# A change to a kernel

A Trainium2 kernel in raw Bass. Each change is traced through the code before it is run; then its result is given, and at the end why.

## The inputs

From the reference program:

~~~python
D_MODEL = 1024
BATCH = 1
SEQ = 512
DEPTH = 1
CHUNK = 64
Q_BLOCK = 128
ROPE_THETA = 500000.0
NORM_EPS = 1e-6
A_HEADS = 8
A_HEAD_DIM = 64
IDX_HEADS = 8
IDX_DIM = 64
TOPK_KEYS = 256
B_HEADS = 4
B_QK_DIM = 64
B_V_DIM = 2 * B_QK_DIM
ROT_DIM = A_HEAD_DIM // 4
N_EXPERTS = 32
TOP_EXPERTS = 4
D_EXPERT = 1024
SWIGLU_LIMIT = 7.0
SWIGLU_ALPHA = 1.702
MOE_BLOCK = 128
SPLITS = (A_HEADS * A_HEAD_DIM,
          A_HEAD_DIM,
          A_HEAD_DIM,
          IDX_HEADS * IDX_DIM,
          IDX_DIM,
          IDX_HEADS,
          B_HEADS * 2 * B_QK_DIM,
          B_HEADS * 2 * B_QK_DIM,
          B_HEADS * B_V_DIM)
D_IN = sum(SPLITS)
SPLIT_OFFSETS = np.cumsum(SPLITS)[:-1].tolist()
D_MIX = A_HEADS * A_HEAD_DIM + B_HEADS * B_V_DIM
kernel_name = 'hybrid_dsa_diffattn_moe_block'
_drawn_inputs = setup_inputs
def setup_inputs(seed: int = 0) -> dict:
    key = jax.random.key(seed)
    ks = jax.random.split(key, 24)
    f32 = jnp.float32
    L = DEPTH
    nrm = lambda k, shape, scale: jax.random.normal(k, shape, f32) * scale
    gain = lambda k, shape: 1.0 + 0.02 * jax.random.normal(k, shape, f32)
    x = jax.random.normal(ks[0], (BATCH, SEQ, D_MODEL), f32)
    offsets = jax.random.randint(ks[1], (BATCH, 1), 0, 4096) * CHUNK
    positions = (offsets + jnp.arange(SEQ)[None, :]).astype(jnp.int32)
    return {
        'x': x,
        'positions': positions,
        'g_attn': gain(ks[2], (L, D_MODEL)),
        'w_in': nrm(ks[3], (L, D_MODEL, D_IN), D_MODEL ** -0.5),
        'g_qa': gain(ks[4], (L, A_HEAD_DIM)),
        'g_ka': gain(ks[5], (L, A_HEAD_DIM)),
        'g_idx_k': gain(ks[6], (L, IDX_DIM)),
        'lambda_q1': nrm(ks[7], (L, B_QK_DIM), 0.1),
        'lambda_k1': nrm(ks[8], (L, B_QK_DIM), 0.1),
        'lambda_q2': nrm(ks[9], (L, B_QK_DIM), 0.1),
        'lambda_k2': nrm(ks[10], (L, B_QK_DIM), 0.1),
        'g_qb': gain(ks[11], (L, B_QK_DIM)),
        'g_kb': gain(ks[12], (L, B_QK_DIM)),
        'g_subln': gain(ks[13], (L, B_V_DIM)),
        'w_o': nrm(ks[14], (L, D_MIX, D_MODEL), D_MIX ** -0.5),
        'g_ffn': gain(ks[15], (L, D_MODEL)),
        'w_router': nrm(ks[16], (L, D_MODEL, N_EXPERTS), D_MODEL ** -0.5),
        'b_router': nrm(ks[17], (L, N_EXPERTS), 0.01),
        'w_gu': nrm(ks[18], (L, N_EXPERTS, D_MODEL, 2 * D_EXPERT), D_MODEL ** -0.5),
        'b_gu': nrm(ks[19], (L, N_EXPERTS, 2 * D_EXPERT), 0.02),
        'w_down': nrm(ks[20], (L, N_EXPERTS, D_EXPERT, D_MODEL), D_EXPERT ** -0.5),
        'b_down': nrm(ks[21], (L, N_EXPERTS, D_MODEL), 0.02),
    }
def setup_inputs(seed=0):
    import zlib
    import numpy as np
    out = dict(_drawn_inputs(seed))
    spreads = {}
    factors = {'g_qa': 4.275,
     'g_ka': 6.712,
     'lambda_k2': 12.84,
     'b_gu': 5.723,
     'b_down': 6.583,
     'b_router': 3.193,
     'g_kb': 2.79}
    for name, (base, spread) in spreads.items():
        noise = np.random.default_rng([zlib.crc32(name.encode()), seed]).standard_normal(out[name].shape)
        drawn = base * np.exp(spread * noise) if base else spread * noise
        out[name] = __import__('jax').numpy.asarray(drawn.astype(out[name].dtype))
    for name, factor in factors.items():
        out[name] = (out[name] * factor).astype(out[name].dtype)
    return out
~~~

## The kernel

This version passes the check below. Parts that the changes do not touch are left out, as marked.

~~~python
import math
from contextlib import ExitStack
import numpy as np
import concourse.bass as bass
from concourse import mybir
ALU = mybir.AluOpType
ACT = mybir.ActivationFunctionType
AX = mybir.AxisListType
F32 = mybir.dt.float32
F32R = mybir.dt.float32r
BF16 = mybir.dt.bfloat16
I32 = mybir.dt.int32
U32 = mybir.dt.uint32
P = 128
SEQ, D = 512, 1024
T = SEQ // P
KD = D // P
# ... lines 18 to 20 left out
HA, HI, HB, HD = 8, 8, 4, 64
# ... lines 22 to 24 left out
E, TOPE, DE = 32, 4, 1024
LIMIT, ALPHA = 7.0, 1.702
LAM_INIT = 0.8 - 0.6 * math.exp(0.0)
FAR = 2 ** 14
# ... lines 29 to 40 left out
WIDTH = [sum(n for _, n in c[1]) for c in CHUNKS] + [512, 512]
ITEMS = [(c, t) for c in range(len(CHUNKS)) for t in range(T) if not (CHUNKS[c][0] == "iq" and t == 0)]
# ... lines 43 to 133 left out
    for st in PLAN:
        if st[0] in kinds:
# ... lines 136 to 146 left out
SCORE = number(("iscore", "score"))
PROD = number(("turn_p",))
HEADED = [u for u in range(len(ITEMS)) if has_heads(u)]
NORMED = [u for u in HEADED if CHUNKS[ITEMS[u][0]][0] != "iq"]
N_TOPK_SCORES = HI * (T - 1)
NG, ND = KD, KD // 2
# ... lines 153 to 160 stand in the diff
          w_gu, b_gu, w_down, b_down, out):
    with ExitStack() as ctx:
        at = {"free": 16512}
        def place(name, shape, dt, offset=None):
            size = int(np.prod(shape[1:])) * mybir.dt.size(dt)
            size = -(-size // 32) * 32
            if offset is None:
                offset = at["free"]
                at["free"] += size
            return nc.alloc_sbuf_tensor_at(name, shape, dt, offset=offset).ap()
        def sem(name):
            return ctx.enter_context(nc.semaphore(name))
        base = at["free"]
        W0 = place("W0", [P, 2, KD, 512], F32R)
        QA = place("QA", [P, HA, SEQ], F32R)
        W1 = place("W1", [P, 2, KD, 512], F32R)
        HT = place("HT", [P, 2, KD, SEQ], F32R)
        QB = place("QB", [P, 2 * HB, SEQ], F32R)
# ... lines 179 to 181 left out
        VB = place("VB", [P, T, 512], F32)
        VA = place("VA", [P, T, HD], F32)
# ... lines 184 to 192 left out
        IQ = QB
# ... lines 194 to 203 left out
        whl = place("whl", [P, HL, 2, 2048], F32R, offset=base + 49152)
# ... lines 205 to 212 stand in the diff
        xg1 = place("xg1", [P, D], F32, offset=o_qb + 45056)
        ysb = place("ysb", [P, D], F32, offset=o_qb + 50176)
        xg0 = place("xg0", [P, D], F32, offset=o_qb + 54272)
# ... lines 216 to 223 stand in the diff
        gden = place("gden", [P, T, E], F32, offset=o_qb + 62464)
        kef = place("kef", [P, T, E], F32, offset=o_qb + 62976)
        ident = place("ident", [P, P], F32)
# ... lines 227 to 263 left out
        iota = place("iota", [P, P], F32)
# ... lines 265 to 281 stand in the diff
        GU, DN, TP = 0, 4, 6
# ... lines 283 to 315 left out
        score_ps = sem("score_ps")
# ... lines 317 to 332 left out
        x1_root = sem("x1_root")
# ... lines 334 to 341 left out
        rank_ps = sem("rank_ps")
# ... lines 343 to 348 stand in the diff
        chunk_hi = sem("chunk_hi")
        chunk_lo = sem("chunk_lo")
        chunk_used = sem("chunk_used")
        slots_ok = sem("slots_ok")
        pick_ok = sem("pick_ok")
        idx_ps = sem("idx_ps")
        idx_ok = sem("idx_ok")
        gates_ok = sem("gates_ok")
        gate_ps = sem("gate_ps")
# ... lines 358 to 365 stand in the diff
        xT_hi = sem("xT_hi")
# ... lines 367 to 375 left out
        yrow_ok = sem("yrow_ok")
        scattered = sem("scattered")
        round_step = sem("round_step")
        def rows_of(t):
            return slice(t * P, (t + 1) * P)
# ... lines 381 to 396 left out
        def split_w_lo(eng, m):
# ... lines 398 to 400 left out
            eng.tensor_tensor(b[:, 1], piece(m), b[:, 0].bitcast(F32), ALU.subtract).then_inc(w_lo, 1)
# ... lines 402 to 424 left out
        def wait_raw(eng, u):
            v = u - 4
            if v >= 0 and has_heads(v):
                eng.wait_ge(heads_lo, HEADED.index(v) + 1)
        def wait_stack(eng, u):
            k = HEADED.index(u)
            last = k - 1 if is_key(u) or (k and is_key(HEADED[k - 1])) else k - 2
# ... lines 432 to 434 left out
        def turned_heads(u, j):
            t = ITEMS[u][1]
            cols = rows_of(t)
# ... lines 438 to 444 left out
            dst = {"iq": IQ, "aq": QA, "bq": QB}[name]
# ... lines 446 to 471 left out
        def is0(r):
            return isinstance(r, int) and r == 0
        def after(eng, s, value):
            if not (isinstance(value, int) and value <= 0):
                eng.wait_ge(s, value)
# ... lines 477 to 488 left out
        def chunk_src(e, c):
            if c < NG:
                return w_gu[0, e, c * P:(c + 1) * P, :]
            return w_down[0, e].rearrange("(q j p) n -> q p j n", q=ND, j=2)[c - NG]
        def slot_ps(j):
            return ps[:, DN + j if j < 2 else TP + 1, 0:1]
        def gates_ps(j):
            return ps[:, DN + j if j < 2 else TP, 0:3]
        def a_of(e):
# ... lines 498 to 503 stand in the diff
            after(eng, chunk_lo, PER_ROUND * r + n - RAW + 1)
            eng.dma_start(w if c < NG else w.rearrange("p (j n) -> p j n", j=2), chunk_src(e, c)) \
               .then_inc(landed[n % RAW], 16)
        def split_hi(act, r, e, c):
# ... lines 508 to 510 left out
            act.activation(whl[:, n % HL, 0, :], wraw[n % RAW], ACT.Copy).then_inc(chunk_hi, 1)
        def split_lo(eng, r, e, c):
            n = chunk_no(e, c)
            eng.wait_ge(chunk_hi, done(r, e, c))
            eng.tensor_tensor(whl[:, n % HL, 1, :], wraw[n % RAW], whl[:, n % HL, 0, :].bitcast(F32),
                              ALU.subtract).then_inc(chunk_lo, 1)
# ... lines 517 to 525 left out
        def _(sp):
            for t in range(T):
                sp.dma_start(xs[:, t, :], x[0, rows_of(t), :]).then_inc(x_in[t], 16)
            for m in range(4 * (WO + 2)):
                c, q = m // 4, m % 4
                if m >= 4:
                    sp.wait_ge(w_lo, m - 3)
# ... lines 533 to 539 left out
                if m == 3:
                    for dst, row in small:
                        sp.dma_start(dst, row, allow_slow_non_contiguous=True).then_inc(small_in, 16)
            sp.wait_ge(values_ok, HB + HA)
            sp.dma_start(GF, bc(g_ffn)).then_inc(gf_in, 16)
            sp.wait_ge(w_lo, 4 * (WO + 2))
            for t in range(T):
                if t >= 1:
                    sp.wait_ge(logit_ps, t)
                if t == T - 1:
                    sp.wait_ge(score_ps, SCORE["all"])
                    for h in range(2):
                        sp.dma_start(bg_raw[E * h:E * h + E, 0:2 * DE], b_gu[0]).then_inc(bg_in, 16)
                        sp.dma_start(bg_raw[E * h:E * h + E, 2 * DE:3 * DE], b_down[0]).then_inc(bg_in, 16)
                sp.dma_start(xres, x[0, rows_of(t), :]).then_inc(xres_in, 16)
# ... lines 555 to 557 left out
                sp.wait_ge(x1_ok, t + 1)
                sp.dma_start(out[0, rows_of(t), :], x1).then_inc(rows_out, 16)
                sp.wait_ge(h2_ok, t + 1)
                sp.dma_start(hd[rows_of(t), :], h2).then_inc(rows_out, 16)
            for c in range(6, NG):
                load_chunk(sp, 0, 0, c)
            def stream(r):
                for e, c in chunks():
                    if not is0(r) or chunk_no(e, c) >= RAW:
# ... lines 567 to 573 stand in the diff
            def link(ins):
                steps[0] += 1
                ins.then_inc(pool_step, 1)
                pool.wait_ge(pool_step, steps[0])
            link(pool.memset(ident, 0.0))
            link(pool.affine_select(out=ident, in_=ident, compare_op=ALU.not_equal, fill=1.0, base=0,
# ... lines 580 to 587 left out
            link(pool.affine_select(out=tri, in_=ones, compare_op=ALU.is_gt, fill=0.0, base=0,
                                    pattern=[[1, P]], channel_multiplier=-1))
# ... lines 590 to 598 stand in the diff
            link(pool.affine_select(out=pick, in_=pick, compare_op=ALU.not_equal, fill=1.0, base=-E,
                                    pattern=[[-1, E + 1]], channel_multiplier=1))
# ... lines 601 to 603 left out
            for st in PLAN:
# ... lines 605 to 608 left out
                elif st[0] == "norm" and st[1] in NORMED:
                    u = st[1]
                    _, view = heads_of(u)
                    pool.wait_ge(scaled, NORMED.index(u) + 1)
# ... lines 613 to 624 left out
                elif st[0] == "mix_norm":
                    pool.wait_ge(yroot, st[1] + 1)
                    link(pool.tensor_tensor(yB, yB, rstd[:, 4, 0:HB].unsqueeze(2)
# ... lines 628 to 633 stand in the diff
            pool.wait_ge(logit_ok, T)
            pool.memset(xg[0], 0.0).then_inc(xg_clear, 1)
# ... lines 636 to 638 left out
            def gather(r, j):
                pool.wait_ge(idx_ok, E * r + j + 1)
                after(pool, xT_ps, 2 * E * r + 2 * max(j - 1, 0))
                if not is0(r):
                    pool.tensor_tensor(passed[:, j:j + 1], zero, zero, ALU.add).then_inc(passed_ok, 1)
# ... lines 644 to 667 stand in the diff
        def _(act):
            act.dma_start(gcol, g_attn[0].rearrange("(k p) -> p k", p=P), allow_slow_non_contiguous=True) \
# ... lines 670 to 676 left out
            for st in PLAN:
# ... lines 678 to 700 left out
                elif kind == "proj":
# ... lines 702 to 705 left out
                    dst = raw[:, u % 4, 0:n] if has_heads(u) else VB[:, ITEMS[u][1], :]
# ... lines 707 to 710 left out
                elif kind == "split_heads":
# ... lines 712 to 720 left out
                    else:
                        act.activation(stk[:, k % 2, 0:n, 0:HD], view, ACT.Copy).then_inc(heads_hi, 1)
                elif kind == "turn_heads":
                    u = st[1]
                    if name_of(u) == "bq":
                        act.wait_ge(score_ps, N_TOPK_SCORES)
                    if name_of(u) == "bk":
                        act.wait_ge(projected, ITEM_NO[(WO - 2, T - 1)] + 1)
                    for j in range(turns_in(st)):
                        g = TURN[st] + j
                        act.wait_ge(turned, g + 1)
                        dst = turned_heads(u, j)[1]
# ... lines 733 to 735 left out
                        act.activation(dst, src, ACT.Copy).then_inc(turn_read[g % 2], 1)
                elif kind == "iscore":
                    v, w = SCORE[st], keys_of(st[1])
                    act.wait_ge(score_ps, v + 1)
# ... lines 740 to 787 left out
                elif kind == "turn_y":
                    t = st[1]
                    for j in range(2):
# ... lines 791 to 794 left out
                        act.activation(yT[:, 0, 4 * j:4 * j + 4, :],
                                       tbank(g).rearrange("p (k n) -> p k n", k=4), ACT.Copy) \
                           .then_inc(hi_ok, 1)
                elif kind == "setup":
                    act.wait_ge(angles, 1)
                    act.activation(sinr[:, :, HALF:ROT], ang, ACT.Sin).then_inc(sines, 1)
                    act.activation(cosr[:, :, 0:HALF], cyc, ACT.Sin).then_inc(sines, 1)
# ... lines 802 to 807 stand in the diff
                    act.wait_ge(acc_ps, T)
# ... lines 809 to 813 left out
                elif kind == "turn_x1":
# ... lines 815 to 820 left out
                    act.activation(x1T[:, 4 * j:4 * j + 4, :], tbank(g + j)
                                   .rearrange("p (k n) -> p k n", k=4), ACT.Copy).then_inc(turn_read[0], 1)
# ... lines 823 to 825 left out
            def slots(r, j):
                after(act, gate_ps, E * r + j - 1)
                after(act, slots_ok, E * r + j)
                for t in range(T):
                    ins = act.activation(ohd[:, t, :], iota, ACT.Abs, bias=rank[:, t, j:j + 1], scale=-1.0)
                ins.then_inc(ohd_ok, 1)
                act.wait_ge(ohd_ok, (E - 2) * r + j - 1)
# ... lines 833 to 842 stand in the diff
                    act.wait_ge(xT_ps, 2 * E * r + 2 * j + b + 1)
                    act.activation(xT[:, 0, 4 * b:4 * b + 4, :],
                                   ps[:, TP + b, :].rearrange("p (k n) -> p k n", k=4), ACT.Copy) \
                       .then_inc(xT_hi, 1)
            def turn_a_hi(r, e):
                if e == E - 1:
                    act.wait_ge(chunk_used, done(r, e, NG - 1))
# ... lines 850 to 856 left out
            def sigmoid(r, e):
                act.wait_ge(chunk_used, done(r, e, NG - 1))
                after(act, act_ok, E * r + e)
                act.activation(acts[:, 0, :].rearrange("p (a n) -> p a n", a=2), ps[:, GU:GU + 2, :], ACT.Sigmoid,
                               scale=ALPHA).then_inc(sig_ok, 1)
# ... lines 862 to 879 stand in the diff
                        pick_gu(r, 1)
                for c in range(LEAD):
# ... lines 882 to 884 left out
                for i in range(1, E):
                    for c in range(LEAD if i == 1 else 0, NG):
# ... lines 887 to 892 left out
                            slots(r, i + 2)
# ... lines 894 to 908 stand in the diff
                split_hi(act, r, E - 1, NG + 2)
                y_rows(r, E - 2)
                split_hi(act, r, E - 1, NG + 3)
# ... lines 912 to 915 left out
        def _(dve):
            steps = [0]
            def link(ins):
                steps[0] += 1
                ins.then_inc(dve_step, 1)
                dve.wait_ge(dve_step, steps[0])
            dve.wait_ge(x_sum, T)
            dve.tensor_scalar(ss[:, 4, 0:T], ss[:, 3, 0:T], 1.0 / D, EPS, ALU.mult, ALU.add).then_inc(x_mean, 1)
            for st in PLAN:
                kind = st[0]
                if kind == "turn_h":
                    k, g = st[1], TURN[st]
                    dve.wait_ge(hi_ok, SPLIT[st] + 1)
                    dve.scalar_tensor_tensor(out=HT[:, 1, k, :], in0=tbank(g), scalar=gcol[:, k:k + 1],
                                             in1=HT[:, 0, k, :].bitcast(F32), op0=ALU.mult,
                                             op1=ALU.subtract).then_inc(turn_read[g % 2], 1)
# ... lines 932 to 935 left out
                elif kind == "sums":
# ... lines 937 to 943 left out
                    if u in NORMED:
# ... lines 945 to 952 left out
                        dve.tensor_scalar(ss[:, k % 4, 0:n], ss[:, k % 4, 0:n], 1.0 / HD, EPS, ALU.mult,
                                          ALU.add).then_inc(summed, 1)
# ... lines 955 to 961 left out
                elif kind == "rope":
# ... lines 963 to 965 left out
                    if u in NORMED:
                        dve.wait_ge(gained, NORMED.index(u) + 1)
# ... lines 968 to 978 left out
                elif kind == "split_heads":
# ... lines 980 to 983 left out
                    if is_key(u):
                        for half_ in range(2):
                            cols = slice(half_ * HD, (half_ + 1) * HD)
# ... lines 987 to 993 left out
                elif kind == "iscore":
                    _, t, h = st
                    v, w = SCORE[st], keys_of(t)
                    dst = work[:, t - 1, 0:w]
# ... lines 998 to 1018 left out
                elif kind == "score":
                    n, v = st[1], SCORE[st]
                    t, j = n // 16, n % 16
                    dve.wait_ge(score_ps, v + 1)
# ... lines 1023 to 1038 left out
                elif kind == "mix_b":
# ... lines 1040 to 1042 left out
                    dve.tensor_scalar(ss[:, 4, 0:HB], ss[:, 4, 0:HB], 1.0 / (2 * HD), EPS, ALU.mult,
                                      ALU.add).then_inc(yss, 1)
# ... lines 1045 to 1060 left out
                elif kind == "setup":
# ... lines 1062 to 1074 left out
                    dve.tensor_scalar(cyc, cyc, -1.0, math.pi / 2, ALU.mult, ALU.add).then_inc(angles, 1)
                    link(dve.tensor_tensor(lamv[:, 0:2, :], lamv[:, 0:2, :], lamv[:, 2:4, :], ALU.mult))
                    dve.tensor_reduce(lams[:, 2:4], lamv[:, 0:2, :], AX.X, ALU.add).then_inc(lam_in, 1)
# ... lines 1078 to 1085 left out
                    dve.wait_ge(gfcol_in, 16)
                    dve.tensor_tensor(wrt, wrt, gfcol.unsqueeze(2).to_broadcast([P, KD, E]), ALU.mult) \
# ... lines 1088 to 1094 stand in the diff
                                      ALU.subtract).then_inc(bg_ok, 1)
                elif kind == "post":
# ... lines 1097 to 1101 left out
                    dve.tensor_tensor(x1.rearrange("p (a n) -> p a n", a=2), ps[:, ACC:ACC + 2, :],
                                      xres.rearrange("p (a n) -> p a n", a=2), ALU.add).then_inc(x1_ok, 1)
# ... lines 1104 to 1108 left out
                elif kind == "post_norm":
                    t = st[1]
                    dve.wait_ge(x1_root, t + 1)
# ... lines 1112 to 1115 left out
                elif kind == "turn_x1":
                    g = TURN[st]
                    j = 1 if g % 2 == 0 else 0
                    dve.wait_ge(turned, g + j + 1)
                    dve.tensor_copy(x1T[:, 4 * j:4 * j + 4, :], tbank(g + j)
# ... lines 1121 to 1128 stand in the diff
                    dve.wait_ge(logit_ok, t + 1)
                    link(dve.max(top8[:, t, :], lg[:, t, :]))
                    link(dve.max_index(idx8[:, t, :], top8[:, t, :], lg[:, t, :]))
                    link(dve.tensor_copy(idxf[:, t, :], idx8[:, t, 0:TOPE]))
                    link(dve.tensor_tensor(one_t, iota[:, 0:E].unsqueeze(1).to_broadcast([P, TOPE, E]),
# ... lines 1134 to 1137 left out
            dve.tensor_tensor(gate, top8[:, :, 0:TOPE], top8[:, :, 0:1].to_broadcast([P, T, TOPE]),
                              ALU.subtract).then_inc(gates_in, 1)
# ... lines 1140 to 1142 left out
            dve.tensor_scalar(rank[:, :, 0:E], kef, -1.0, None, ALU.add).then_inc(routed, 1)
# ... lines 1144 to 1146 left out
            def spread_gates():
# ... lines 1148 to 1151 left out
                link(dve.tensor_tensor(one.rearrange("p t k e -> p (t k) e"),
                                       iota[:, 0:E].unsqueeze(1).to_broadcast([P, T * TOPE, E]),
                                       idxf.rearrange("p t k -> p (t k)").unsqueeze(2)
                                       .to_broadcast([P, T * TOPE, E]), ALU.is_equal))
                link(dve.tensor_tensor(onek.rearrange("p t k e -> p (t k) e"),
                                       one.rearrange("p t k e -> p (t k) e"),
# ... lines 1158 to 1163 stand in the diff
                        ins.then_inc(gates_ok, 1)
                    else:
                        link(ins)
                        link(dve.tensor_tensor(gden, gden, tokg[:, :, 0:E, n], ALU.subtract))
            def first_slots(r, j):
                if j == 0 and is0(r):
# ... lines 1170 to 1172 left out
                for t in range(T):
# ... lines 1174 to 1185 stand in the diff
                    dve.wait_ge(xT_hi, 2 * E * r + 2 * j + b + 1)
                    dve.tensor_tensor(xT[:, 1, 4 * b:4 * b + 4, :],
# ... lines 1188 to 1193 stand in the diff
                    dve.tensor_tensor(a_of(e)[:, 1, 4 * b:4 * b + 4, :],
                                      ps[:, TP + b, :].rearrange("p (k n) -> p k n", k=4),
                                      a_of(e)[:, 0, 4 * b:4 * b + 4, :].bitcast(F32), ALU.subtract) \
                       .then_inc(aT_lo, 1)
            def lin(r, e):
                dve.wait_ge(chunk_used, done(r, e, NG - 1))
                dve.tensor_scalar(acts[:, 1, :].rearrange("p (a n) -> p a n", a=2), ps[:, GU + 2:GU + 4, :],
                                  LIMIT + 1.0, 1.0 - LIMIT, ALU.min, ALU.max).then_inc(lin_ok, 1)
            def activate(r, e):
# ... lines 1203 to 1207 left out
                after(dve, aT_ps, 2 * E * r + 2 * e)
                dve.scalar_tensor_tensor(out=acts[:, 2, :].rearrange("p (a n) -> p a n", a=2),
                                         in0=ps[:, GU:GU + 2, :], scalar=LIMIT,
                                         in1=acts[:, 1, :].rearrange("p (a n) -> p a n", a=2),
                                         op0=ALU.min, op1=ALU.mult).then_inc(act_ok, 1)
# ... lines 1213 to 1219 stand in the diff
                slot_rows(r, 0)
                slot_rows(r, 1)
# ... lines 1222 to 1233 stand in the diff
                    split_lo(dve, r, 1, c)
                lin(r, 0)
# ... lines 1236 to 1260 left out
        def _(pe):
# ... lines 1262 to 1273 left out
            for st in PLAN:
# ... lines 1275 to 1277 left out
                elif kind == "proj":
# ... lines 1279 to 1284 left out
                    dst = ps[:, ACC + u % 2, 0:WIDTH[c]]
# ... lines 1286 to 1291 left out
                elif kind == "turn_heads":
                    u = st[1]
                    pe.wait_ge(heads_lo, HEADED.index(u) + 1)
                    for j in range(turns_in(st)):
                        turn(TURN[st] + j, [s_.bitcast(F32) for s_ in turned_heads(u, j)[0]])
                elif kind == "iscore":
# ... lines 1298 to 1303 left out
                    dst = ps[:, S_BANK + v % 2, 0:w]
                    pe.matmul(dst, IQ[:, h, rows_of(t)], KAI[:, 0, 0, 0:w], start=True, stop=False)
                    pe.matmul(dst, IQ[:, h, rows_of(t)], KAI[:, 0, 1, 0:w], start=False, stop=True) \
                      .then_inc(score_ps, 1)
                elif kind == "score":
# ... lines 1309 to 1314 left out
                    dst = ps[:, S_BANK + v % 2, 0:w]
# ... lines 1316 to 1326 left out
                    pe.matmul(dst, q, keys[1], start=False, stop=True).then_inc(score_ps, 1)
# ... lines 1328 to 1334 left out
                elif kind == "values":
# ... lines 1336 to 1343 left out
                    for b in range(t + 1):
                        if which == "B":
                            dst, val = ps[:, OB, h * P:(h + 1) * P], VB[:, b, h * P:(h + 1) * P]
                        else:
                            dst, val = ps[:, OA, h * HD:(h + 1) * HD], VA[:, b, :]
# ... lines 1349 to 1382 left out
            for t in range(T):
                dst = ps[:, TP + 1, t * E:(t + 1) * E]
# ... lines 1385 to 1387 left out
            for b in range(T):
                ins = pe.matmul(ps[:, TP + 1, T * E:(T + 1) * E], ones, selb[:, b, :], start=(b == 0),
                                stop=(b == T - 1))
            ins.then_inc(rank_ps, 1)
            def find(r, j):
# ... lines 1393 to 1407 stand in the diff
                if j:
                    pe.wait_ge(gslot_ok, E * r + min(j + 2, E))
                after(pe, aT_lo, 2 * E * r + 2 * max(j - 1, 0))
# ... lines 1411 to 1416 left out
            def turn_a(r, e):
                pe.wait_ge(act_ok, E * r + e + 1)
                for b in range(2):
                    for k in range(4):
# ... lines 1421 to 1426 stand in the diff
                w = whl[:, chunk_no(e, c) % HL].rearrange("p s (j n) -> p s j n", j=nj)
                last = c in (NG - 1, NCH - 1)
                for j in range(nj):
# ... lines 1430 to 1436 stand in the diff
                pe.wait_ge(pick_ok, E * r + i + 1)
                after(pe, act_ok, E * r + i)
                for q, bank in enumerate(banks):
                    ins = pe.matmul(bank, sel_gu, bgs[:, 512 * q:512 * q + 512], start=True, stop=False)
                ins.then_inc(bias_mm, 1)
            def gate_up(r, i):
                banks = [ps[:, GU + q, :] for q in range(4)]
# ... lines 1444 to 1446 left out
                for c in range(NG):
# ... lines 1448 to 1468 stand in the diff
                    chunk_products(r, e, c, [[a_of(e)[:, a, k + j, :] for j in range(2)] for a in range(2)], banks)
                    if e == E - 2 and c == NG + 1:
                        turn_a(r, E - 1)
            def pe_round(r):
                if is0(r):
                    pe.wait_ge(routed, 1)
# ... lines 1475 to 1481 stand in the diff
                    pe.wait_ge(bg_ok, 2)
# ... lines 1483 to 1485 left out
                for j in range(2):
                    pe.wait_ge(idx_ok, E * r + j + 1)
# ... lines 1488 to 1517 left out
~~~

## The check

Each version is built for the chip and then run in the instruction-level simulator with its race detector on. The run must end, and the outputs must be finite and agree with the reference within bounds. A version can fail by a data race, a semaphore race, a deadlock, NaN or inf, wrong values, a read of memory that it has not written, or a refusal by the build. The simulator fills memory that was never written with NaN and refuses most reads of bytes that still belong to an earlier tile. The race detector takes semaphore waits and drains, with what follows from them, as order. Queue order serves between TensorE's matmuls and transposes, except in the row-tile case below; on another engine it does not order a compute instruction's write after an earlier compute instruction's read, whatever the distance. It also counts as data races, when nothing orders them, two engines on one PSUM bank and 32-partition quadrant, reads included; two matmuls from different row tiles of one tiling mode into one bank and quadrant; and two Pool instructions in which different Q7 cores both read or both write the same 16 partitions, the cores being counted from each operand's start partition. A wait on an engine's compute instruction covers its earlier compute instructions. Most reads of SBUF or PSUM bytes last written under another tensor's name are refused, padding included.

## Change 1, to the kernel above

~~~diff
--- before.py
+++ after.py
@@ -153,8 +153,9 @@
 NCH = NG + ND
 PER_ROUND = NCH * E
 RAW, HL = 8, 4
-LEAD = 3
+LEAD = 2
 SIG_TOP = 1.0 / (1.0 + math.exp(-ALPHA * LIMIT))
+DENSE_AT = [(0, 3), (0, 5), (1, 1), (1, 3)]
 ROUNDS = SEQ // P
 def build(nc, x, positions, g_attn, w_in, g_qa, g_ka, g_idx_k, lambda_q1, lambda_k1,
           lambda_q2, lambda_k2, g_qb, g_kb, g_subln, w_o, g_ffn, w_router, b_router,
@@ -205,8 +206,8 @@
         o_qb = base + 49152 + 65536
         wraw = [place(f"wraw{s}", [P, 2048], F32, offset=base + 8192 * s if s < 6 else o_qb + 66560 + 8192 * (s - 6))
                 for s in range(RAW)]
-        bgs = place("bgs", [2 * E, 3072], F32R, offset=o_qb)
-        bg_raw = place("bg_raw", [2 * E, 3072], F32, offset=o_qb + 12288)
+        bgs = place("bgs", [P, 3072], F32R, offset=o_qb)
+        bg_raw = place("bg_raw", [P, 3072], F32, offset=o_qb + 12288)
         aT = place("aT", [P, 2, KD, P], F32R, offset=o_qb + 16384)
         xT = place("xT", [P, 2, KD, P], F32R, offset=o_qb + 24576)
         acts = place("acts", [P, 3, 1024], F32, offset=o_qb + 32768)
@@ -216,8 +217,9 @@
         xg = [xg0, xg1]
         oh = place("oh", [P, 2, T, P], BF16, offset=o_qb + 82944)
         rank = place("rank", [P, T, E + 1], F32, offset=o_qb + 63488)
-        sel_gu = place("sel_gu", [2 * E, P], F32R, offset=o_qb + 64800)
-        sel_dn = place("sel_dn", [2 * E, P], F32R, offset=o_qb + 65312)
+        sel_gu = place("sel_gu", [P, P], F32R, offset=o_qb + 64800)
+        gdup = place("gdup", [P, T, 2, E], F32, offset=o_qb + 49152)
+        gT = place("gT", [2 * E, 2, T * P], F32R, offset=o_qb + 12288)
         at["free"] = kept
         one = place("one", [P, T, TOPE, E], F32, offset=o_qb + 58368)
         onek = place("onek", [P, T, TOPE, E], F32, offset=o_qb + 60416)
@@ -265,17 +267,15 @@
         tri = place("tri", [P, P], BF16)
         ones = place("ones", [P, P], BF16)
         tokf = place("tokf", [P, 1], F32)
-        tok1 = place("tok1", [P, T], BF16)
-        tokg = place("tokg", [P, T, E + 1, 3], BF16)
-        tok128 = place("tok128", [P, T], BF16)
+        tokg = place("tokg", [P, T, E + 1, 5], BF16)
         idx = place("idx", [P, E], U32)
         gslot = place("gslot", [P, E + 1], F32)
         zero = place("zero", [P, 1], U32)
         passed = place("passed", [P, 2 * E], U32)
-        ohd = place("ohd", [P, T, P], BF16)
+        ohd = place("ohd", [P, T, P], BF16, offset=o_qb + 58368)
         cmax = place("cmax", [P, 1], F32)
         cnt = place("cnt", [P, 1], I32)
-        pick = place("pick", [2 * E, E + 1], F32)
+        pick = place("pick", [P, E + 1], F32)
         assert at["free"] <= nc.sbuf_usable_end, at["free"]
         ps = ctx.enter_context(nc.psum_tensor("ps", [P, 8, 512], F32))
         S_BANK, TP_BANK, ACC, OB, OA = 0, 2, 4, 6, 7
@@ -343,6 +343,7 @@
         routed = sem("routed")
         counted = sem("counted")
         bg_in = sem("bg_in")
+        bg_zero = sem("bg_zero")
         bg_hi = sem("bg_hi")
         bg_ok = sem("bg_ok")
         landed = [sem(f"landed{s}") for s in range(RAW)]
@@ -358,8 +359,11 @@
         gslot_ok = sem("gslot_ok")
         ohd_ok = sem("ohd_ok")
         passed_ok = sem("passed_ok")
-        sel_ok = sem("sel_ok")
-        down_bias_mm = sem("down_bias_mm")
+        gdup_ok = sem("gdup_ok")
+        gT_ps = sem("gT_ps")
+        gT_hi = sem("gT_hi")
+        gT_lo = sem("gT_lo")
+        dense_ps = sem("dense_ps")
         xg_clear = sem("xg_clear")
         gathered = [sem("gathered0"), sem("gathered1")]
         xT_ps = sem("xT_ps")
@@ -498,6 +502,7 @@
             return xT if e == E - 1 else aT
         def dn_bank(e):
             return GU if e == E - 1 else DN
+        found_ps = ps[:, TP, 0:5]
         def load_chunk(eng, r, e, c):
             n = chunk_no(e, c)
             w = wraw[n % RAW]
@@ -567,7 +572,7 @@
                         load_chunk(sp, r, e, c)
             stream(0)
             more_rounds(sp, stream)
-            sp.wait_ge(scattered, 16 * E)
+            sp.wait_ge(scattered, 16 * (T + E))
         @block.gpsimd
         def _(pool):
             steps = [0]
@@ -590,9 +595,9 @@
             link(pool.iota(tokf, pattern=[[0, 1]], base=0, channel_multiplier=1,
                            allow_small_or_imprecise_dtypes=True))
             link(pool.memset(tokg, 0.0))
-            link(pool.tensor_copy(tok1, tokf.to_broadcast([P, T])))
+            link(pool.tensor_copy(tokg[:, :, :, 3], tokf.unsqueeze(2).to_broadcast([P, T, E + 1])))
             for t in range(T):
-                link(pool.memset(tok128[:, t:t + 1], float(P * t - FAR)))
+                link(pool.memset(tokg[:, t, :, 4], float(P * t - FAR)))
             link(pool.memset(pick, 0.0))
             link(pool.affine_select(out=pick, in_=pick, compare_op=ALU.not_equal, fill=1.0, base=0,
                                     pattern=[[-1, E + 1]], channel_multiplier=1))
@@ -628,6 +633,11 @@
                                             .to_broadcast([P, HB, 2 * HD]), ALU.mult))
                     pool.tensor_tensor(yB, yB, gsub.unsqueeze(1).to_broadcast([P, HB, 2 * HD]), ALU.mult) \
                         .then_inc(yb_ok, 1)
+                elif st[0] == "biases":
+                    pool.wait_ge(score_ps, SCORE["all"])
+                    pool.wait_ge(x1_root, T - 1)
+                    pool.memset(bg_raw[2 * E:P, :], 0.0).then_inc(bg_zero, 1)
+                    pool.wait_ge(bg_zero, 1)
                 elif st[0] == "post_mean":
                     pool.wait_ge(x1_mean, st[1] + 1)
                     pool.tensor_tensor(tss[:, 2:3], tss[:, 1:2], half[:, 0:1], ALU.pow).then_inc(x1_root, 1)
@@ -644,24 +654,33 @@
                 pool.indirect_dma_start(xg[j % 2], None, hd, bass.IndirectOffsetOnAxis(ap=idx[:, j:j + 1], axis=0),
                                         bounds_check=SEQ - 1, oob_is_err=False).then_inc(gathered[j % 2], 16)
             def scatter(r, e):
-                pool.wait_ge(yrow_ok, E * r + e + 1)
-                after(pool, scattered, 16 * (E * r + e))
+                pool.wait_ge(yrow_ok, T + E * r + e + 1)
+                pool.wait_ge(scattered, 16 * (T + E * r + e))
                 if not is0(r):
                     pool.tensor_tensor(passed[:, E + e:E + e + 1], zero, zero, ALU.add).then_inc(passed_ok, 1)
                 pool.indirect_dma_start(out[0], bass.IndirectOffsetOnAxis(ap=idx[:, e:e + 1], axis=0),
                                         ysb, None, bounds_check=SEQ - 1, oob_is_err=False,
                                         compute_op=ALU.add).then_inc(scattered, 16)
+            def add_dense(t):
+                pool.wait_ge(yrow_ok, t + 1)
+                after(pool, scattered, 16 * t)
+                pool.dma_start(out[0, rows_of(t), :], ysb, accum_op=ALU.add).then_inc(scattered, 16)
             def pool_round(r):
                 gather(r, 0)
                 gather(r, 1)
                 for i in range(E + 2):
+                    if is0(r) and i == 0:
+                        add_dense(0)
+                    if is0(r) and i == 1:
+                        for t in range(1, T):
+                            add_dense(t)
                     if i >= 2:
                         scatter(r, i - 2)
                     if i + 2 < E:
                         gather(r, i + 2)
                 if not is0(r):
                     pool.wait_ge(passed_ok, 2 * E * r)
-                    pool.wait_ge(scattered, 16 * (E * r + E))
+                    pool.wait_ge(scattered, 16 * (T + E * r + E))
             pool_round(0)
             more_rounds(pool, pool_round)
         @block.scalar
@@ -802,6 +821,7 @@
                     act.wait_ge(lam_in, 1)
                     act.activation(lams[:, 0:2], lams[:, 2:4], ACT.Exp).then_inc(lam_exp, 1)
                 elif kind == "biases":
+                    act.wait_ge(bg_zero, 1)
                     act.wait_ge(bg_ok, 1)
                     act.activation(bgs, bg_raw, ACT.Copy).then_inc(bg_hi, 1)
                 elif kind == "post_norm" and st[1] == T - 1:
@@ -833,10 +853,15 @@
                 act.activation(oh[:, j % 2], ohd, ACT.Relu, bias=1.0, scale=-1.0).then_inc(slots_ok, 1)
             def pick_gu(r, e):
                 after(act, bias_mm, E * r + e)
-                act.activation(sel_gu, pick[:, e:e + 1].to_broadcast([2 * E, P]), ACT.Copy).then_inc(pick_ok, 1)
-            def pick_dn(r, e):
-                after(act, down_bias_mm, E * r + e)
-                act.activation(sel_dn, pick[:, e:e + 1].to_broadcast([2 * E, P]), ACT.Copy).then_inc(sel_ok, 1)
+                act.activation(sel_gu, pick[:, e:e + 1].to_broadcast([P, P]), ACT.Copy).then_inc(pick_ok, 1)
+            def turn_g_hi():
+                act.wait_ge(gT_ps, 1)
+                act.activation(gT[:, 0, :], ps[0:2 * E, TP, :], ACT.Copy).then_inc(gT_hi, 1)
+            def dense_rows(t):
+                act.wait_ge(dense_ps, t + 1)
+                after(act, scattered, 16 * t)
+                act.activation(ysb.rearrange("p (a n) -> p a n", a=2), ps[:, DN:DN + 2, :], ACT.Copy) \
+                   .then_inc(yrow_ok, 1)
             def turn_x_hi(r, j):
                 after(act, chunk_used, PER_ROUND * r if j == 0 else done(r, j - 1, NG - 1))
                 for b in range(2):
@@ -862,18 +887,21 @@
             def y_rows(r, e):
                 act.wait_ge(chunk_used, done(r, e, NCH - 1))
                 act.wait_ge(gslot_ok, E * r + e + 1)
-                after(act, scattered, 16 * (E * r + e))
+                act.wait_ge(scattered, 16 * (T + E * r + e))
                 act.activation(ysb.rearrange("p (a n) -> p a n", a=2), ps[:, dn_bank(e):dn_bank(e) + 2, :], ACT.Copy,
                                scale=gslot[:, e:e + 1]).then_inc(yrow_ok, 1)
             def act_round(r):
                 pick_gu(r, 0)
-                pick_dn(r, 0)
                 if is0(r):
                     split_hi(act, 0, 0, 2)
                     split_hi(act, 0, 0, 3)
                 turn_x_hi(r, 0)
                 for c in range(HL if is0(r) else 0, NG):
                     split_hi(act, r, 0, c)
+                    if is0(r) and c == 4:
+                        turn_g_hi()
+                    if is0(r) and c == 7:
+                        dense_rows(0)
                     if c == 5:
                         slots(r, 2)
                     if c == 6:
@@ -894,15 +922,14 @@
                         if c == 6:
                             if i + 1 < E:
                                 pick_gu(r, i + 1)
-                            if i >= 2:
-                                pick_dn(r, i - 1)
+                        if is0(r) and i == 1 and c in (2, 5, 7):
+                            dense_rows((2, 5, 7).index(c) + 1)
                     for c in range(NG, NCH - 1):
                         split_hi(act, r, i - 1, c)
                     sigmoid(r, i)
                     if i + 1 < E:
                         turn_x_hi(r, i + 1)
                     split_hi(act, r, i - 1, NCH - 1)
-                pick_dn(r, E - 1)
                 split_hi(act, r, E - 1, NG)
                 split_hi(act, r, E - 1, NG + 1)
                 turn_a_hi(r, E - 1)
@@ -1088,7 +1115,7 @@
                        .then_inc(wrt_ok, 1)
                 elif kind == "biases":
                     dve.wait_ge(bg_in, 64)
-                    dve.tensor_scalar(bg_raw[:, DE:2 * DE], bg_raw[:, DE:2 * DE], 1.0, None, ALU.add) \
+                    dve.tensor_scalar(bg_raw[0:2 * E, DE:2 * DE], bg_raw[0:2 * E, DE:2 * DE], 1.0, None, ALU.add) \
                        .then_inc(bg_ok, 1)
                     dve.wait_ge(bg_hi, 1)
                     dve.tensor_tensor(bgs[E:2 * E, :], bg_raw[E:2 * E, :], bgs[E:2 * E, :].bitcast(F32),
@@ -1121,8 +1148,6 @@
                                     .rearrange("p (k n) -> p k n", k=4)).then_inc(turn_read[1], 1)
                 elif kind == "route":
                     t = st[1]
-                    if t == T - 1:
-                        split_lo(dve, 0, 0, 0)
                     dve.wait_ge(logit_ps, t + 1)
                     dve.scalar_tensor_tensor(out=lg[:, t, :], in0=ps[:, ACC, 0:E], scalar=tss[:, 2:3], in1=brt,
                                              op0=ALU.mult, op1=ALU.add).then_inc(logit_ok, 1)
@@ -1158,6 +1183,8 @@
                                        gate.rearrange("p t k -> p (t k)").unsqueeze(2)
                                        .to_broadcast([P, T * TOPE, E]), ALU.mult))
                 link(dve.tensor_reduce(gden, onek.rearrange("p t k e -> p t e k"), AX.X, ALU.add))
+                dve.tensor_copy(gdup, gden.unsqueeze(2).to_broadcast([P, T, 2, E])).then_inc(gdup_ok, 1)
+                dve.wait_ge(gdup_ok, 1)
                 for n in range(3):
                     ins = dve.tensor_copy(tokg[:, :, 0:E, n], gden)
                     if n == 2:
@@ -1174,12 +1201,17 @@
                     ins = dve.tensor_scalar(oh[:, j, t, :], iota, rank[:, t, j:j + 1], None, ALU.is_equal)
                 ins.then_inc(slots_ok, 1)
             def slot_rows(r, j):
-                dve.wait_ge(idx_ps, E * r + j + 1)
-                dve.tensor_scalar(idx[:, j:j + 1], slot_ps(j), float(FAR), None, ALU.add) \
-                   .then_inc(idx_ok, 1)
+                if j < 2:
+                    dve.wait_ge(idx_ps, 2 * r + j + 1)
+                    dve.tensor_scalar(idx[:, j:j + 1], slot_ps(j), float(FAR), None, ALU.add) \
+                       .then_inc(idx_ok, 1)
+                else:
+                    dve.wait_ge(gate_ps, E * r + j + 1)
+                    dve.tensor_scalar(idx[:, j:j + 1], found_ps[:, 3:4], found_ps[:, 4:5], float(FAR), ALU.add, ALU.add) \
+                       .then_inc(idx_ok, 1)
             def slot_gates(r, j):
                 dve.wait_ge(gate_ps, E * r + j + 1)
-                dve.tensor_reduce(gslot[:, j:j + 1], gates_ps(j), AX.X, ALU.add) \
+                dve.tensor_reduce(gslot[:, j:j + 1], gates_ps(j) if j < 2 else found_ps[:, 0:3], AX.X, ALU.add) \
                    .then_inc(gslot_ok, 1)
             def turn_x_lo(r, j):
                 for b in range(2):
@@ -1188,6 +1220,10 @@
                                       ps[:, TP + b, :].rearrange("p (k n) -> p k n", k=4),
                                       xT[:, 0, 4 * b:4 * b + 4, :].bitcast(F32), ALU.subtract) \
                        .then_inc(xT_lo, 1)
+            def turn_g_lo():
+                dve.wait_ge(gT_hi, 1)
+                dve.tensor_tensor(gT[:, 1, :], ps[0:2 * E, TP, :], gT[:, 0, :].bitcast(F32),
+                                  ALU.subtract).then_inc(gT_lo, 1)
             def turn_a_lo(r, e):
                 for b in range(2):
                     dve.wait_ge(aT_hi, 2 * E * r + 2 * e + b + 1)
@@ -1213,7 +1249,7 @@
             def dve_round(r):
                 if not is0(r):
                     dve.wait_ge(gate_ps, E * r)
-                    dve.wait_ge(scattered, 16 * E * r)
+                    dve.wait_ge(scattered, 16 * (T + E * r))
                     dve.tensor_scalar(iota, iota, float(P), None, ALU.add).then_inc(round_step, 1)
                 first_slots(r, 0)
                 first_slots(r, 1)
@@ -1222,12 +1258,15 @@
                 if is0(r):
                     most_rows()
                     spread_gates()
-                    split_lo(dve, 0, 0, 1)
+                    split_lo(dve, 0, 0, 0)
                 turn_x_lo(r, 0)
-                slot_gates(r, 0)
-                slot_gates(r, 1)
-                for c in range(2 if is0(r) else 0, NG):
+                for c in range(1 if is0(r) else 0, NG):
                     split_lo(dve, r, 0, c)
+                    if c == 1:
+                        slot_gates(r, 0)
+                        slot_gates(r, 1)
+                    if is0(r) and c == 4:
+                        turn_g_lo()
                 slot_rows(r, 2)
                 slot_gates(r, 2)
                 for c in range(LEAD):
@@ -1393,15 +1432,21 @@
                 pe.wait_ge(slots_ok, E * r + j + 1)
                 dst = slot_ps(j)
                 for t in range(T):
-                    pe.matmul(dst, oh[:, j % 2, t, :], tok1[:, t:t + 1], start=(t == 0), stop=False)
-                    ins = pe.matmul(dst, oh[:, j % 2, t, :], tok128[:, t:t + 1], start=False,
+                    pe.matmul(dst, oh[:, j % 2, t, :], tokg[:, t, j, 3:4], start=(t == 0), stop=False)
+                    ins = pe.matmul(dst, oh[:, j % 2, t, :], tokg[:, t, j, 4:5], start=False,
                                     stop=(t == T - 1))
                 ins.then_inc(idx_ps, 1)
             def find_gates(r, j):
                 if is0(r) and j == 0:
                     pe.wait_ge(gates_ok, 1)
                 for t in range(T):
-                    ins = pe.matmul(gates_ps(j), oh[:, j % 2, t, :], tokg[:, t, j, :],
+                    ins = pe.matmul(gates_ps(j), oh[:, j % 2, t, :], tokg[:, t, j, 0:3],
+                                    start=(t == 0), stop=(t == T - 1))
+                ins.then_inc(gate_ps, 1)
+            def find_both(r, j):
+                pe.wait_ge(slots_ok, E * r + j + 1)
+                for t in range(T):
+                    ins = pe.matmul(found_ps, oh[:, j % 2, t, :], tokg[:, t, j, :],
                                     start=(t == 0), stop=(t == T - 1))
                 ins.then_inc(gate_ps, 1)
             def turn_x(r, j):
@@ -1421,6 +1466,20 @@
                         ins = pe.transpose(ps[:, TP + b, k * P:(k + 1) * P],
                                            acts[:, 2, (4 * b + k) * P:(4 * b + k + 1) * P], ident)
                     ins.then_inc(aT_ps, 1)
+            def turn_g():
+                pe.wait_ge(gdup_ok, 1)
+                for t in range(T):
+                    ins = pe.transpose(ps[0:2 * E, TP, rows_of(t)], gdup[:, t].rearrange("p a e -> p (a e)"), ident)
+                ins.then_inc(gT_ps, 1)
+            def dense_bias(t):
+                pe.wait_ge(gT_lo, 1)
+                after(pe, yrow_ok, t)
+                for q in range(2):
+                    cols = slice(2 * DE + 512 * q, 2 * DE + 512 * q + 512)
+                    for a in range(2):
+                        ins = pe.matmul(ps[:, DN + q, :], gT[:, a, rows_of(t)], bgs[0:2 * E, cols],
+                                        start=(a == 0), stop=(a == 1))
+                ins.then_inc(dense_ps, 1)
             def chunk_products(r, e, c, a, banks):
                 pe.wait_ge(chunk_lo, done(r, e, c))
                 nj = len(a[0])
@@ -1430,7 +1489,8 @@
                     for n, (x_, b) in enumerate(((0, 0), (0, 1), (1, 0))):
                         for q, bank in enumerate(banks):
                             ins = pe.matmul(bank, a[x_][j], w[:, b, j, 512 * q:512 * q + 512],
-                                            start=False, stop=last and j == nj - 1 and n == 2)
+                                            start=c == NG and j == 0 and n == 0,
+                                            stop=last and j == nj - 1 and n == 2)
                 ins.then_inc(chunk_used, 1)
             def gate_up_bias(r, i):
                 banks = [ps[:, GU + q, :] for q in range(4)]
@@ -1448,21 +1508,19 @@
                     chunk_products(r, i, c, [[xT[:, a, c, :]] for a in range(2)], banks)
                     if c == 0 and i:
                         turn_a(r, i - 1)
+                    if is0(r) and i == 0 and c == 0:
+                        turn_g()
+                    if is0(r) and (i, c) in DENSE_AT:
+                        dense_bias(DENSE_AT.index((i, c)))
                     if c == 5 and i + 2 < E:
                         after(pe, aT_lo, 2 * E * r + 2 * i)
-                        find(r, i + 2)
-                        find_gates(r, i + 2)
+                        find_both(r, i + 2)
             def down(r, e):
                 banks = [ps[:, dn_bank(e) + q, :] for q in range(2)]
-                pe.wait_ge(sel_ok, E * r + e + 1)
                 if e == E - 1:
                     pe.wait_ge(act_ok, E * r + E)
                 else:
-                    after(pe, yrow_ok, E * r + e)
-                for q, bank in enumerate(banks):
-                    ins = pe.matmul(bank, sel_dn, bgs[:, 2 * DE + 512 * q:2 * DE + 512 * q + 512],
-                                    start=True, stop=False)
-                ins.then_inc(down_bias_mm, 1)
+                    pe.wait_ge(yrow_ok, T + E * r + e)
                 pe.wait_ge(aT_lo, 2 * E * r + 2 * e + 2)
                 for c in range(NG, NCH):
                     k = 2 * (c - NG)
@@ -1475,7 +1533,7 @@
                 else:
                     pe.wait_ge(aT_lo, 2 * E * r)
                     pe.wait_ge(act_ok, E * r)
-                    pe.wait_ge(yrow_ok, E * r)
+                    pe.wait_ge(yrow_ok, T + E * r)
                 find(r, 0)
                 find(r, 1)
                 if is0(r):
~~~

### Trace

1. The hunks in order.
- Constants: `LEAD` 3→2, new `DENSE_AT`.
- `bgs`, `bg_raw`, `sel_gu`, `pick` grow to 128 rows; `sel_dn` goes; `gdup` and `gT` are new.
- `tokg` gets five columns, replacing `tok1`/`tok128`; `ohd` moves onto `one`.
- New semaphores `bg_zero`, `gdup_ok`, `gT_*`, `dense_ps`; `found_ps` is TP columns 0:5.
- Pool: rows 64..127 zeroed, `add_dense`, scatter counts shifted by T.
- ACT: `turn_g_hi`, `dense_rows`, `pick_dn` removed.
- DVE: `split_lo(0,0,0)` and `slot_gates` move, `slot_rows` gets two forms, `gdup` copy and `turn_g_lo` are added.
- PE: `find_both`, `turn_g`, `dense_bias`; the down bias matmul is removed and the start flag moves to chunk NG.

2. Bytes from `o_qb`. `bgs` is 0..12288 and `bg_raw` 12288..24576. `gT` is 2*512*4 = 4096, so 12288..16384, ending where `aT` starts. `xg1` ends at 49152; `gdup` is 4*2*32*4 = 1024, ending at 50176, where `ysb` begins. `ohd` is 1024 bytes, 58368..59392, inside `one`. `rank` ends at 64016 and `sel_gu` is 64800..65312. In the free area `tokg` grows from 792 to 1320 bytes while `ohd`'s 1024 leave, so it shrinks.

3. Can `ohd` overwrite `one` while it is read? The first writer is `slots(0,2)`, after `gate_ps` >= 1. That increment comes from `find_gates(0,0)`, which waits `gates_ok` 1, raised after the read in `spread_gates`. Ordered.

4. Rows 64..127 of `bg_raw`. Pool waits `SCORE["all"]`, then memsets and raises `bg_zero`; ACT waits it before the 128-row copy. These bytes begin in QB, whose score reads are over. Pool also waits `x1_root` >= 3, its own counter. This needs three `post_mean` steps earlier in PLAN, whose order is left out. DVE's "biases" needs `bg_in` 64, and SP issues those loads after `logit_ps` 3, so the step already sits behind the third tile's logits. No printed line shows a cycle.

5. `pick`: the selects set p = j and p = 32 + j. Row 64 gets a one only in column 32, never used for e < 32. The 128-row bias product therefore adds zeros from rows 64 up, and `bgs` there is finite zero.

6. Is `gT` written over a live `bg_raw`? `turn_g` follows PE's `pe.wait_ge(bg_ok, 2)`, and the second `bg_ok` comes with DVE's last read. ACT waits `gT_ps`, which closes it. `turn_g` uses TP after chunk 0, when `turn_x(0)`'s bank has been consumed; the wait before chunk 0 is left out, though `xT` cannot be multiplied without it.

7. `gden` is reduced by subtraction in the split loop. `gdup` is copied beforehand and `gdup_ok` waited, so it keeps full gates. `gT` holds gates twice, rows e and 32+e, matching bias high and low parts. Two passes give (g_hi+g_lo)*(b_hi+b_lo): the routed sum of down biases, which the removed bias gave per expert after the `gslot` scale.

8. Start flag: `c == NG and j == 0 and n == 0` fires once per down bank, before any other product. Gate/up chunks never equal 8, and their bias starts the group. The Trainium skill's PSUM page says a start matmul clears bits for its bank and quadrants; each down bank holds one group.

9. First dense trips. PE chunk 3, then `dense_bias(0)` waits `gT_lo`. DVE gives it after `split_lo` 4, needing ACT's `split_hi` 4, needing chunk 0 used: met. ACT's `turn_g_hi` needs `gT_ps`, issued after chunk 0: met. DN and DN+1 held `gates_ps(0/1)`; `slot_gates` ran at c == 1, before `turn_g_lo`, so that wait covers those reads.

10. At (0,5) PE waits `yrow_ok` 1. ACT reaches `dense_rows(0)` after `split_hi` 7, needing chunk 3 used; `slots(0,2)` on the way needs `gate_ps` 1, `slots_ok` 2. Met. At (1,1) PE waits `yrow_ok` 2: `dense_rows(1)` at i = 1, c = 2 is reached because LEAD is 2. It needs `scattered` 16 from `add_dense(0)`. At (1,3) PE waits 3: `dense_rows(2)` at c = 5 needs chunk (1,1) used for its whl slot, and `scattered` 32. Pool reaches `add_dense(1)` past `gather(2)`, which needs `idx_ok` 3 from `find_both(2)` at (0,5). No cycle.

11. Does `dense_rows(3)` finish before `down(0)`? Down waits `yrow_ok` 4; down(e) waits 4+e for e < E - 1. `y_rows(e)` and `scatter(e)` wait `scattered` 16*(4+e). For e = 31 the last scatter makes 16*36, the SP value. In later rounds PE waits `T + E*r` before reusing DN and GU.

12. Do accumulates collide in DRAM? Each Pool DMA waits the previous count in full. The first must follow SP's `out` rows; the explicit line is left out, but `gather` reads `hd` under the same `rows_out` and precedes it. The Trainium skill's DMA page makes accumulate legal only from GpSimd, which is the issuer here.

13. `find_both`. One PSUM tensor input plus a pointer scalar in PSUM: the PSUM page excludes pointer scalars from the one-input limit. Values: p + (128t - 16384) + 16384; -16384, -16256, -16128, -16000 are exact in bf16. An empty slot yields 16384, out of bounds and skipped.

14. TP under `find_both(i+2)`: PE waits `aT_lo` 2i, covering `turn_a(i-1)` reads, and at i = 0 `gT_lo` was waited at (0,3). The next TP write, `turn_x(i+1)`, waits `gslot_ok` i+3, and `slot_gates(2)` follows `slot_rows(2)`. Later pairs on DVE are left out.

15. Counts: `idx_ps` is 2 per round and `slot_rows` waits 2r+j+1; `gate_ps` stays 32. Does DVE write `tokg` 0..2 while `find` reads columns 3 and 4? `slot_rows(0,1)` waits `idx_ps` 2 before `spread_gates`, so it is ordered. The `oh` parity reuse is covered by `gate_ps` >= j-1.

16. Moved `split_lo(0,0,0)`: chunk 0's first reader waits `chunk_lo` 1, and SP's chunk 8 load merely waits longer. `dense_bias` uses 64 contraction rows starting at row 0, the same as the old bias matmuls; no second row tile is involved.

17. No fault follows from the printed lines. The riskiest accesses are `dense_bias` on DN, closed by `gT_lo` and `yrow_ok`, and the Pool zeroing, closed by `score_ps`, `x1_root` and `bg_zero`. The residual risk is the unseen PLAN position of "biases". The forecast is a pass.

Verdict before the run: it passes the check (chance of passing: 80 in 100).

### Result

The version passed the check. It also gave the right result on a Trainium2 chip.

## Why change 1 passed

A near version deadlocked:

~~~text
DeadlockException: Deadlock detected!
simulate(): machine quiescent with 50 timeline(s) still parked — deadlock:
  core 0 I-11041: parked on SemWait { wait: SyncWait { sync_type: semaphore, id: 180, ant_name: Some("chunk_hi"), wait_mode: sem_ge_imm, wait_value: Some(15), wait_reg: None }, receive_overhead_ns: 7 }
  core 0 I-17060: parked on SemWait { wait: SyncWait { sync_type: semaphore, id: 211, ant_name: Some("yrow_ok"), wait_mode: sem_ge_imm, wait_value: Some(2), wait_reg: None }, receive_overhead_ns: 29 }
[cut]
~~~

From that version to this one:

~~~diff
--- before.py
+++ after.py
@@ -923,6 +923,6 @@
                             if i + 1 < E:
                                 pick_gu(r, i + 1)
-                        if is0(r) and i == 1 and c in (1, 5, 7):
-                            dense_rows((1, 5, 7).index(c) + 1)
+                        if is0(r) and i == 1 and c in (2, 5, 7):
+                            dense_rows((2, 5, 7).index(c) + 1)
                     for c in range(NG, NCH - 1):
                         split_hi(act, r, i - 1, c)
~~~

The riskiest place is the handshake between PE's `dense_bias` and ACT's `dense_rows` over the `DN` banks. It is a code rule: `dense_bias(t)` runs `after(pe, yrow_ok, t)`, and `dense_rows(t)` waits `dense_ps` t + 1. The first three `dense_rows` calls must therefore be issued, in order, and `down(0)`, which waits `yrow_ok` 4, needs the fourth.

ACT's loop for expert 1 is `for c in range(LEAD if i == 1 else 0, NG)`, and `LEAD = 2`, so c runs 2 to 7. With `c in (2, 5, 7)` it issues `dense_rows` 1, 2 and 3. Each is reachable: `dense_rows(1)` at c = 2 needs `dense_ps` 2, raised at (0, 5), and `scattered` 16.

The near version tested `(1, 5, 7)`. c = 1 never occurs there, so `dense_rows(1)` was never issued and `yrow_ok` stayed at 1. PE then reached `dense_bias(2)` at (1, 1) and parked on `yrow_ok` 2. The message prints a wait for that value without naming its engine; Pool's `add_dense(1)` waits for the same value. ACT would go on to `dense_rows(2)` at c = 5 and wait for `dense_ps` 3, which only that parked PE step raises. The wait on `chunk_hi` 15 is likely DVE's `split_lo` of expert 1, chunk 6: 8 + 6 = 14 chunks would be split before ACT stops. The chunk numbering itself is not printed.

The trace in hindsight. Steps 9, 10 and 11 decided it: they ran the dense trips, and step 10 noted that `dense_rows(1)` at c = 2 "is reached because LEAD is 2", the call that the near version lost by testing c = 1. Steps 4, 6, 12 and 14 leaned on left-out lines: the order of "biases" in PLAN, the wait before chunk 0, the wait for the `out` rows, and the later DVE pairs. The pass settles for the simulator that none of these deadlocked or raced in this version. The chip run gave the right result separately; it does not prove each order.

To carry over. When calls are hung on particular trips of a loop whose start depends on a constant such as `LEAD`, list the trips that really occur and check that every call is issued, and that it does not itself wait for something that the other engine does only after its wait for that call's increment.
